# A change to a kernel

A Trainium2 kernel in raw Bass. Each change is traced through the code before it is run; then its result is given, and at the end why.

## The inputs

From the reference program:

~~~python
D_MODEL = 2048
BATCH = 1
SEQ = 512
DEPTH = 1
CHUNK = 64
HEAD_DIM = 64
SWA_Q_HEADS = D_MODEL // 128
SWA_KV_HEADS = SWA_Q_HEADS // 4
SWA_WINDOW = 128
SWA_WINDOW_CHUNKS = SWA_WINDOW // CHUNK
SB_HEADS = D_MODEL // 128
SB_BLOCK = 128
N_MEM = 256
X_HEADS = 4
X_HEAD_DIM = 128
FFN_HIDDEN = -(-8 * D_MODEL // 768) * 256
ROPE_THETA = 10000.0
NORM_EPS = 1e-6
NEG_INF = -1e30
SWA_Q_W = SWA_Q_HEADS * HEAD_DIM
SWA_KV_W = SWA_KV_HEADS * HEAD_DIM
SB_W = SB_HEADS * HEAD_DIM
IN_SPLITS = (SWA_Q_W, SWA_Q_W + SWA_KV_W, SWA_Q_W + 2 * SWA_KV_W,
             SWA_Q_W + 2 * SWA_KV_W + SB_W, SWA_Q_W + 2 * SWA_KV_W + 2 * SB_W)
IN_WIDTH = SWA_Q_W + 2 * SWA_KV_W + 3 * SB_W
kernel_name = "hybrid_swa_sink_stickbreaking_gated_block"
_drawn_inputs = setup_inputs
def setup_inputs(seed: int = 0) -> dict:
    key = jax.random.key(seed)
    ks = jax.random.split(key, 24)
    f32 = jnp.float32
    def w(k, shape, fan_in):
        return jax.random.normal(k, shape, f32) * (fan_in ** -0.5)
    def gain(k, shape):
        return 1.0 + 0.02 * jax.random.normal(k, shape, f32)
    x = jax.random.normal(ks[0], (BATCH, SEQ, D_MODEL), f32)
    mem = jax.random.normal(ks[1], (BATCH, N_MEM, D_MODEL), f32)
    offset = jax.random.randint(ks[2], (BATCH, 1), 0, 4096, dtype=jnp.int32)
    positions = (jnp.arange(SEQ, dtype=jnp.int32)[None, :] + offset).astype(jnp.int32)
    return {
        "x": x,
        "mem": mem,
        "positions": positions,
        "norm_mix_g": gain(ks[3], (DEPTH, D_MODEL)),
        "w_in": w(ks[4], (DEPTH, D_MODEL, IN_WIDTH), D_MODEL),
        "sinks": 0.5 * jax.random.normal(ks[5], (DEPTH, SWA_Q_HEADS), f32),
        "w_branch_a": w(ks[6], (DEPTH, SWA_Q_W, D_MODEL), SWA_Q_W),
        "w_branch_b": w(ks[7], (DEPTH, SB_W, D_MODEL), SB_W),
        "w_gate": w(ks[8], (DEPTH, D_MODEL, 2 * D_MODEL), D_MODEL),
        "b_gate": 0.02 * jax.random.normal(ks[9], (DEPTH, 2 * D_MODEL), f32),
        "w_out": w(ks[10], (DEPTH, D_MODEL, D_MODEL), D_MODEL),
        "norm_cross_g": gain(ks[11], (DEPTH, D_MODEL)),
        "norm_mem_g": gain(ks[12], (DEPTH, D_MODEL)),
        "w_xq": w(ks[13], (DEPTH, D_MODEL, X_HEADS * X_HEAD_DIM), D_MODEL),
        "w_xkv": w(ks[14], (DEPTH, D_MODEL, 2 * X_HEADS * X_HEAD_DIM), D_MODEL),
        "w_xo": w(ks[15], (DEPTH, X_HEADS * X_HEAD_DIM, D_MODEL), X_HEADS * X_HEAD_DIM),
        "norm_ffn_g": gain(ks[16], (DEPTH, D_MODEL)),
        "w_gu": w(ks[17], (DEPTH, D_MODEL, 2 * FFN_HIDDEN), D_MODEL),
        "w_down": w(ks[18], (DEPTH, FFN_HIDDEN, D_MODEL), FFN_HIDDEN),
        "final_norm_g": gain(ks[19], (D_MODEL,)),
    }
def setup_inputs(seed=0):
    import zlib
    import numpy as np
    out = dict(_drawn_inputs(seed))
    spreads = {}
    factors = {'norm_mix_g': 6.066,
     'sinks': 8.0,
     'b_gate': 8.0,
     'norm_cross_g': 8.0,
     'norm_mem_g': 8.0,
     'norm_ffn_g': 4.146,
     'final_norm_g': 2.915}
    for name, (base, spread) in spreads.items():
        noise = np.random.default_rng([zlib.crc32(name.encode()), seed]).standard_normal(out[name].shape)
        drawn = base * np.exp(spread * noise) if base else spread * noise
        out[name] = __import__('jax').numpy.asarray(drawn.astype(out[name].dtype))
    for name, factor in factors.items():
        out[name] = (out[name] * factor).astype(out[name].dtype)
    return out
~~~

## The kernel

This version passes the check below. Parts that the changes do not touch are left out, as marked.

~~~python
import numpy as np
from contextlib import ExitStack, contextmanager
import concourse.bass as bass
from concourse import mybir
P = 128
D = 2048
S = 512
KT = D // P
HD = 64
HALF = HD // 2
SWA_HEADS, SWA_KV = D // 128, D // 128 // 4
SWA_W, KV_W = SWA_HEADS * HD, SWA_KV * HD
# ... lines 13 to 17 left out
FFN = -(-8 * D // 768) * 256
UK = 8
RING = 4
AHEAD = RING - 1
GROUP = 4
GROUPS = FFN // P // GROUP
# ... lines 24 to 37 left out
DIRECT = 2
MIXES = (FFN // P - DIRECT) // 2
MIX_UNITS = 8
U_MIX = U_FFN + 4 * DIRECT
U_DOWN = U_MIX + MIX_UNITS * MIXES
# ... lines 43 to 54 left out
SH = S // 2
PIECES = [(m, slice(0, S)) for m in range(WHOLE)] + [(m, slice(SH * h, SH * (h + 1))) for h in range(2)
# ... lines 57 to 59 left out
SCALED = [(0, 0, 4), (0, 4, 8), (0, 8, 12), (0, 12, 16), (1, 0, 4), (1, 4, 8), (1, 8, 12), (1, 12, 14), (1, 14, 16)]
# ... lines 61 to 69 left out
ROPED_FOR = tuple(max(ROPED.index(f"q{2 * d + 1}"), ROPED.index(f"k{2 * d // 4}")) + 1 for d in range(DUOS))
ROTATED = ((3, 4), (5, 6), (8, 9))
SB_OFF = (0, 512, 1024, 896)
SB_LEN = tuple(S - P * j for j in range(QT))
SB_COLS = sum(SB_LEN)
ROUND = float(3 << 22)
TWO_PI = (6.28125, 0.0019350051879882812, float(2 * np.pi - 6.28125 - 0.0019350051879882812))
PI_DOWN = 3.1415925
MERGED_EARLY = 6
WARMING = 12
B11, B12, B21, B22 = ((slice(UK * k, UK * (k + 1)), slice(S // 2 * t, S // 2 * (t + 1)))
                      for k in range(2) for t in range(2))
# ... lines 82 to 92 stand in the diff
    def at(self, k=0):
        v = self.n + k
        for i, stride in self.loops:
            v = i * stride + v
        return v
    def add(self, k=1):
        self.n += k
@contextmanager
def repeat(eng, times, strides):
    with eng.Fori(0, times) as i:
        began = [(t, t.n, s) for t, s in strides]
# ... lines 104 to 110 left out
def block_kernel(nc, w, xT, xN, memT, params, rope_const, pos, out):
    F32, F32R, BF16, I32 = mybir.dt.float32, mybir.dt.float32r, mybir.dt.bfloat16, mybir.dt.int32
    ALU, ACT, AX = mybir.AluOpType, mybir.ActivationFunctionType, mybir.AxisListType
    ctx = ExitStack()
    with ctx:
        def sb(name, shape, dt, stack=ctx):
            return stack.enter_context(nc.sbuf_tensor(name, shape, dt))
        def sem(name):
            return ctx.enter_context(nc.semaphore(name))
# ... lines 120 to 132 left out
        over_lo, over_hi = (over[:, n, :, :] for n in range(2))
# ... lines 134 to 158 left out
        with ExitStack() as a:
            sb("place_of_t_hi", [P, KT, S], F32, a)
            cg = sb("cg", [P, 2, S], F32, a)
            cu = sb("cu", [P, 2, S], F32, a)
# ... lines 163 to 176 left out
        with ExitStack() as a:
            mem = sb("mem", [P, KT, NM], F32, a)
        with ExitStack() as a:
            kx = sb("kx", [P, XH, NM], F32, a)
            vx = sb("vx", [P, 2, XH * XD], F32, a)
            s_x = sb("s_x", [P, 4, NM], F32, a)
            pt_x = sb("pt_x", [P, 2, S], F32, a)
        gt, sg = cg[:, 0, :], cu[:, 0, :]
        va_t = tuple(pr[0][:, 4 * n:4 * n + 4, :].rearrange("p a b -> p (a b)") for n in range(2))
        pos_t = qa[:, 0:S]
        gate_b, gate_a = (scaled, vt), (pos_t, rb)
# ... lines 188 to 194 stand in the diff
        half_done = sem("half_done")
        acc_free = sem("acc_free")
        par_in, pos_in, mem_in = sem("par_in"), sem("pos_in"), sem("mem_in")
        x_in = [sem(f"x_in{n}") for n in range(KT // X_TILES)]
        const_ready = sem("const_ready")
        x_tokens_in = [sem(f"x_tokens_in{t}") for t in range(QT)]
        token_squared, diag_ready, rstd_in = sem("token_squared"), sem("diag_ready"), sem("rstd_in")
        h_hi, h_lo = sem("h_hi"), sem("h_lo")
        mg_hi, mg_lo = sem("mg_hi"), sem("mg_lo")
        mem_hi, mem_lo = sem("mem_hi"), sem("mem_lo")
        cross_squared, cross_summed = sem("cross_squared"), sem("cross_summed")
# ... lines 206 to 211 left out
        u_ready, a_ready, a_hi_done, a_lo_done = (sem(n) for n in ("u_ready", "a_ready", "a_hi_done", "a_lo_done"))
        o_hi_done = sem("o_hi_done")
        ps_free = sem("ps_free")
        qk_hi_done, qk_lo_done = sem("qk_hi_done"), sem("qk_lo_done")
        tr_done, v_hi_done, va_ready = sem("tr_done"), sem("v_hi_done"), sem("va_ready")
        sig_ready, mix_ready = sem("sig_ready"), sem("mix_ready")
        ang_ready, trig_ready = sem("ang_ready"), sem("trig_ready")
        rot_ready, qa_ready = sem("rot_ready"), sem("qa_ready")
        s_done, max_ready, exp_ready, prob_ready = (sem(n) for n in ("s_done", "max_ready", "exp_ready", "prob_ready"))
        ptr_done, pt_ready = sem("ptr_done"), sem("pt_ready")
        hid_hi, hid_lo = sem("hid_hi"), sem("hid_lo")
# ... lines 223 to 229 stand in the diff
        x_gained, t_made, t_hi_done, t_lo_done = (sem(n) for n in ("x_gained", "t_made", "t_hi_done", "t_lo_done"))
        sums_made = sem("sums_made")
        gated, hid_made, products_read = sem("gated"), sem("hid_made"), sem("products_read")
        products_done = sem("products_done")
        gate_t = nc.dram_tensor("gate_t", (FFN // P // 2, P, 2, S), F32).ap()
        up_t = nc.dram_tensor("up_t", (FFN // P // 2, P, 2, S), F32).ap()
        x_spill = nc.dram_tensor("x_spill", (P, KT, S), F32).ap()
        piece_done, gained = sem("piece_done"), sem("gained")
        out_ready, stored = sem("out_ready"), sem("stored")
        act_step, dve_step = sem("act_step"), sem("dve_step")
# ... lines 240 to 259 left out
        def hid_tile(slot, k):
            return act_tile(UK + GROUP * slot + k)
        def mix_raw(n):
            if n % 4 >= 2:
                return (over_lo, over_hi)[n % 4 - 2][:, 0:UK, SH:S]
            return raw[:, 2 * (n % 4):2 * (n % 4) + 2, :].rearrange("p r (b c) -> p (r b) c", b=4)
        def mix_half(hi, n):
            if n % 3 == 0:
                return (wm_hi if hi else wm_lo)[:]
            ring = (w_hi if hi else w_lo)[:].rearrange("p r (b c) -> p (r b) c", b=4)
            return ring[:, 7 * (n % 3 - 1):7 * (n % 3), :]
        def hid_part(slot, b):
            return slice(UK + GROUP * slot + b, UK + GROUP * slot + b + 2)
        def sig_tmp(b):
            return (cg, cu)[b // 2][:]
# ... lines 275 to 284 stand in the diff
        block = ctx.enter_context(nc.Block())
        @block.sync
        def _(sp):
            def weights(n):
                if n >= RING:
                    sp.wait_ge(lo_done, n - RING + 1)
                sp.dma_start(raw[:, n % RING, :], w[n, :, :]).then_inc(raw_in[n % RING], 16)
            def features(c):
                part = slice(X_TILES * c, X_TILES * (c + 1))
                sp.dma_start(x[:, part, :], xT[:, part, :]).then_inc(x_in[c], 16)
            def tokens(t):
                sp.dma_start(x_tokens[:, t, :], xN[:, t, :]).then_inc(x_tokens_in[t], 16)
# ... lines 297 to 314 left out
            def ring(first, end):
                with sp.Fori(first, end) as i:
                    for s in range(RING):
                        sp.wait_ge(lo_done, i * RING + (s - RING + 1))
                        sp.dma_start(raw[:, s, :], w[i * RING + s, :, :]).then_inc(raw_in[s], 16)
            ring(2, U_OUT // RING + 1)
            sp.wait_ge(unit_done, U_OUT)
            for n in range(U_OUT + RING, U_OUT + 2 * RING):
                for c in range(2 * (n % RING), 2 * (n % RING) + 2):
                    part = slice(X_TILES * c, X_TILES * (c + 1))
                    sp.dma_start(x[:, part, :], xT[:, part, :]).then_inc(x_in[c], 16)
                sp.wait_ge(lo_done, n - RING + 1)
                sp.dma_start(raw[:, n % RING, :], w[n, :, :]).then_inc(raw_in[n % RING], 16)
            sp.wait_ge(mix_ready, KT)
            sp.dma_start(mem[:], memT).then_inc(mem_in, 16)
            ring(U_OUT // RING + 2, U_XO // RING)
            def spill(c):
                part = slice(X_TILES * c, X_TILES * (c + 1))
                sp.wait_ge(acc_free, A_XO + X_TILES * (c + 1))
                sp.dma_start(x_spill[:, part, :], x[:, part, :]).then_inc(x_spilled[c // 2 % 2], 16)
# ... lines 335 to 337 left out
                    spill(n - U_XO - 7)
                if n == U_XO + 13:
                    spill(7)
                    break
            for n in range(U_XO + 14, U_MIX):
                weights(n)
            for n in range(MIX_UNITS * MIXES):
                if n == 2:
                    sp.wait_ge(unit_done, U_MIX - 1)
                elif n != 3:
# ... lines 348 to 360 stand in the diff
                sp.dma_start(x[:, part, :], x_spill[:, part, :]).then_inc(x_back[c], 16)
            def late_weights(n):
                sp.wait_ge(lo_done, U_DOWN - 3 if n < 2 else U_DOWN - 2 if n < 4 else U_DOWN + n - RING + 1)
                sp.dma_start(raw[:, n % RING, :], w[U_DOWN + n, :, :]).then_inc(raw_in[n % RING], 16)
            for n in range(4):
# ... lines 366 to 373 stand in the diff
            for c in range(4, 8):
                x_in_again(c)
            for n in range(5, UNITS - U_DOWN):
                late_weights(n)
                g, at = divmod(n - 5, KT // 2)
                if at == 0 and g and g + 1 < GROUPS:
                    sp.wait_ge(unit_done, U_DOWN + KT // 2 * g)
                    hidden_in(g + 1)
            for n, (h, first, end) in enumerate(SCALED):
                tiles_, cols = slice(first, end), slice(SH * h, SH * (h + 1))
                sp.wait_ge(out_ready, n + 1)
                sp.dma_start(out[tiles_, :, cols].rearrange("m p s -> p m s"), x[:, tiles_, cols]).then_inc(stored, 16)
            sp.wait_ge(stored, 16 * len(SCALED))
        @block.gpsimd
        def _(pool):
            step = Tally()
            def link(ins):
                ins.then_inc(sq_ready, 1)
                step.add()
                pool.wait_ge(sq_ready, step.at())
# ... lines 394 to 404 left out
            def squares(tile, tmp, total):
                link(nc.gpsimd.tensor_tensor(tmp, tile, tile, ALU.mult))
# ... lines 407 to 423 left out
                    .then_inc(cross_summed, 1)
                pool.wait_ge(cross_summed, m + 1)
            for n in range(MIX_UNITS * MIXES):
                part = mix_raw(n)
                pool.wait_ge(mix_in[n % 4], 16 * (n // 4 + 1))
                link(nc.gpsimd.tensor_tensor(part[:, 4, :], part[:, 0, :], part[:, 1, :], ALU.subtract))
                link(nc.gpsimd.tensor_tensor(part[:, 5:7, :], part[:, 0:5:4, :],
                                             part[:, 3:4, :].broadcast_to([P, 2, 2 * P]), ALU.add))
                nc.gpsimd.tensor_tensor(part[:, 7, :], part[:, 2, :], part[:, 6, :], ALU.subtract).then_inc(sums_made, 1)
            for g in range(1, GROUPS):
# ... lines 434 to 440 stand in the diff
        @block.scalar
        def _(act):
            act.dma_start(par[:], params).then_inc(par_in, 16)
            hd, step, pair, out_no, tr = Tally(), Tally(), Tally(), Tally(), Tally()
            def link(ins):
                ins.then_inc(act_step, 1)
                step.add()
                act.wait_ge(act_step, step.at())
            converted = Tally()
            def convert(ahead=RING - 1):
                s = converted.n % RING
                loop = [(i, st // RING) for i, st in converted.loops]
                turn = converted.n // RING + 1 - (MIX_UNITS * MIXES // RING if converted.n >= U_DOWN else 0)
                for i, st in loop:
                    turn = i * st + turn
                act.wait_ge(raw_in[s], turn * 16)
                if converted.loops or converted.n >= RING:
                    act.wait_ge(unit_done, converted.at(-ahead))
                nc.scalar.activation(w_hi[:, s, :], raw[:, s, :], ACT.Copy).then_inc(hi_done, 1)
                converted.add()
            def units(n=1):
                for _ in range(n):
                    convert()
# ... lines 464 to 468 left out
            convert()
# ... lines 470 to 556 left out
            def gates(gate_tiles, first, merge=lambda first, n: None):
                def turn(m):
                    units(2)
                    out_no.add(2)
                    for b in range(2):
                        units(2)
                        sigmoid(gate_tiles[b], m + (b + 2 + first))
# ... lines 564 to 598 left out
            swa = Tally()
# ... lines 600 to 656 left out
            def merged_high(first, n):
                act.wait_ge(unit_done, U_OUT - 2)
                for m in range(first, first + n):
# ... lines 660 to 669 left out
            for half, dst in ((0, act_hi), (1, act2_hi)):
                with repeat(act, 2, [(converted, 4), (out_no, 4)]) as i:
                    for b in range(4):
                        units()
                        x_high(dst[:, i * 4 + b, :], i * 4 + (b + UK * half), G_CROSS)
            act.wait_ge(unit_done, U_X)
            act.wait_ge(mem_in, 16)
            def mem_high(first, n):
                for m in range(first, first + n):
# ... lines 679 to 744 left out
            def store_gate(p):
                act.dma_start(gate_t[p, :, :, :], cg[:]).then_inc(gate_stored, 16)
            def store_up(p):
                act.dma_start(up_t[p, :, :, :], cu[:]).then_inc(up_stored, 16)
            def direct_copy(dst):
                act.wait_ge(unit_done, U_FFN + 2 * (out_no.n - A_FFN + 1))
                out_no.add()
                nc.scalar.activation(dst, acc[(out_no.n - 1) % 2][:], ACT.Copy).then_inc(acc_free, 1)
            def hidden_high(slot, b):
                part = hid_part(slot, b)
                act.wait_ge(hid_mixed, mixed_no.at(1))
                mixed_no.add()
# ... lines 757 to 767 stand in the diff
            x_gain([*range(4), *range(UK, UK + 4)])
            act.wait_ge(x_spilled[1], 64)
            x_gain([*range(4, UK), *range(UK + 4, KT)])
            act.wait_ge(cross_summed, KT)
            direct_copy(cg[:, 0, :])
            units()
            std(4, ps[0], rstd, S)
            nc.scalar.preload_act_table_set("sigmoid_and_others")
            mixed_high(0)
            units()
            mixed_high(1)
            units()
            direct_copy(cu[:, 0, :])
            units()
            mix_convert()
            direct_copy(cg[:, 1, :])
            mix_convert()
            direct_copy(cu[:, 1, :])
            act.wait_ge(acc_free, A_DOWN)
            store_gate(0)
# ... lines 788 to 797 stand in the diff
                    act.wait_ge(products_read, READ_STEPS * (2 * p - 1))
# ... lines 799 to 807 stand in the diff
                    convert(2)
# ... lines 809 to 815 stand in the diff
                    store_up(p)
                if not last:
                    mix_convert(2)
            def group(slot):
                units(2)
                sigmoid_high(slot, 0)
                units(2)
                sigmoid_high(slot, 2)
                units()
                hidden_high(slot, 0)
# ... lines 826 to 838 left out
            def final_std(h):
                cols = slice(SH * h, SH * (h + 1))
# ... lines 841 to 843 left out
            with repeat(act, (GROUPS - 1) // 2, [(converted, KT), (mixed_no, 4), (sig_no, 4)]):
# ... lines 845 to 857 left out
        def _(dve):
            hd, step, pair, out_no, tr, sig = Tally(), Tally(), Tally(), Tally(), Tally(), Tally()
            converted, swa, hid = Tally(), Tally(), Tally()
            def link(ins):
                ins.then_inc(dve_step, 1)
                step.add()
                dve.wait_ge(dve_step, step.at())
            def units(n=1):
                for _ in range(n):
                    s = converted.n % RING
                    dve.wait_ge(hi_done, converted.at(1))
                    nc.vector.tensor_tensor(w_lo[:, s, :], raw[:, s, :], f(w_hi[:, s, :]), ALU.subtract)\
                        .then_inc(lo_done, 1)
                    converted.add()
# ... lines 872 to 875 left out
            unit = Tally()
# ... lines 877 to 880 left out
            def scale_out(dst, k=2):
                unit.add(k)
                dve.wait_ge(unit_done, unit.at())
                nc.vector.tensor_tensor(dst, output()[:], rstd[:], ALU.mult).then_inc(acc_free, 1)
# ... lines 885 to 889 left out
            h = Tally()
            def x_low(dst, hi, m, gain):
                dve.wait_ge(h_hi, h.at(1))
                nc.vector.scalar_tensor_tensor(dst, x[:, m, :], par[:, bass.ds(m + gain, 1)], f(hi),
                                               ALU.mult, ALU.subtract).then_inc(h_lo, 1)
# ... lines 895 to 905 left out
            for t in range(QT):
                last = nc.vector.tensor_scalar(diag[:, P * t:P * (t + 1)], ident[:], token_stat[:, 2, t:t + 1], None,
                                               ALU.mult)
            last.then_inc(diag_ready, 1)
            units(2)
            def z_out(n):
                dve.wait_ge(z_done, hd.at(1 + n))
                nc.vector.scalar_tensor_tensor(zb[n][:], ps[n][:, 0:SB_COLS], HD ** -0.5, sb_mask[:],
                                               ALU.mult, ALU.add).then_inc(zb_ready, 1)
# ... lines 915 to 918 left out
            def running_sum(n):
                dve.wait_ge(p_ready, hd.at(1 + n))
                for at, length in zip(SB_OFF, SB_LEN):
                    cols = slice(at, at + length)
                    last = nc.vector.tensor_tensor_scan(pf[n][:, cols], ones[:, 0:1].broadcast_to([P, length]),
                                                        pf[n][:, cols], 0.0, ALU.mult, ALU.add)
# ... lines 925 to 936 left out
            qk = Tally()
# ... lines 938 to 990 left out
            nc.vector.tensor_tensor(scaled[:], ps[1][:, 0:S], rstd[:], ALU.mult).then_inc(acc_free, 1)
# ... lines 992 to 1004 left out
            mixed = Tally()
            def gates(gate_tiles, first_pass):
                def branches(m, last=False):
                    for b in range(2):
# ... lines 1009 to 1017 left out
                        nc.vector.tensor_tensor(dst if first_pass else g, output()[:], g, ALU.mult)\
# ... lines 1019 to 1041 left out
            def merged_low(first, n):
                for m in range(first, first + n):
# ... lines 1044 to 1049 left out
            link(nc.vector.tensor_scalar(sin_t[:], sin_t[:], rc[:, 0:1], None, ALU.mult))
            link(nc.vector.tensor_scalar(pos_t, sin_t[:], 1 / (2 * np.pi), None, ALU.mult))
            link(nc.vector.tensor_scalar(pos_t, pos_t, ROUND, None, ALU.add))
            link(nc.vector.tensor_scalar(pos_t, pos_t, -ROUND, None, ALU.add))
            for c in TWO_PI:
                link(nc.vector.scalar_tensor_tensor(sin_t[:], pos_t, -c, sin_t[:], ALU.mult, ALU.add))
            link(nc.vector.tensor_scalar(cos_t[:], sin_t[:], np.pi / 2, None, ALU.add))
            link(nc.vector.tensor_scalar(pos_t, cos_t[:], np.pi, -2 * np.pi, ALU.is_gt, ALU.mult))
# ... lines 1058 to 1060 left out
            def rope(r):
# ... lines 1062 to 1072 left out
                link(nc.vector.tensor_tensor(dst, chunks(output()), chunks(cos_t), ALU.mult))
                nc.vector.tensor_tensor(rb[:], rb[:], sin_t[:], ALU.mult).then_inc(acc_free, 1)
# ... lines 1075 to 1080 left out
            def swa_max(d, hf):
# ... lines 1082 to 1087 left out
                for n in range(2):
                    sink = SINK + 2 * d + n
                    last = nc.vector.tensor_scalar(st[:, 0, 4 * n:4 * n + 4], st[:, 0, 4 * n:4 * n + 4],
                                                   HD ** -0.5, par[:, sink:sink + 1], ALU.mult, ALU.max)
                link(last)
                link(nc.vector.tensor_scalar(st[:, 1, :], st[:, 0, :], -1.0, None, ALU.mult))
# ... lines 1094 to 1098 left out
            def swa_prob(d, hf):
# ... lines 1100 to 1103 left out
                nc.vector.tensor_tensor(pr[hf][:], ps[hf][:, 0:2 * S].rearrange("p (b k) -> p b k", b=8),
                                        st[:, 5, :].unsqueeze(2).broadcast_to([P, 8, P]), ALU.mult)\
# ... lines 1106 to 1120 left out
            link(nc.vector.scalar_tensor_tensor(sin_t[:], sin_t[:], rc[:, 1:2], rstd[:], ALU.mult, ALU.mult))
            link(nc.vector.tensor_tensor(cos_t[:], cos_t[:], rstd[:], ALU.mult))
# ... lines 1123 to 1173 left out
            for half, hi, lo in ((0, act_hi, act_lo), (1, act2_hi, act2_lo)):
                with repeat(dve, 2, [(converted, 4), (unit, 4), (out_no, 4), (h, 4)]) as i:
                    for b in range(4):
# ... lines 1177 to 1179 left out
                        add_out(i * 4 + (b + UK * half))
                        x_low(lo[:, i * 4 + b, :], hi[:, i * 4 + b, :], i * 4 + (b + UK * half), G_CROSS)
            def mem_low(first, n):
                for m in range(first, first + n):
                    dve.wait_ge(mem_hi, m + 1)
                    nc.vector.scalar_tensor_tensor(mem_lo_v[:, m, :], mem[:, m, :], par[:, G_MEM + m:G_MEM + m + 1],
                                                   f(mem_hi_v[:, m, :]), ALU.mult, ALU.subtract).then_inc(mem_lo, 1)
# ... lines 1187 to 1193 left out
            def kv_out(dst):
                unit.add(2)
                dve.wait_ge(unit_done, unit.at())
                nc.vector.tensor_tensor(dst, output()[:, 0:NM], mem_stat[:], ALU.mult).then_inc(acc_free, 1)
# ... lines 1198 to 1205 left out
            def x_max(n):
# ... lines 1207 to 1209 left out
                nc.vector.tensor_scalar(stat_x[:, 1, :], stat_x[:, 0, :], -XD ** -0.5, None, ALU.mult)\
                    .then_inc(max_ready, 1)
            def x_prob(n):
                dve.wait_ge(exp_ready, swa.at(1))
                link(nc.vector.reciprocal(stat_x[:, 0, :], stat_x[:, 2, :]))
                nc.vector.tensor_tensor(s_x[:], s_x[:], stat_x[:, 0, :].unsqueeze(2).broadcast_to([P, 4, NM]),
                                        ALU.mult).then_inc(prob_ready, 1)
# ... lines 1217 to 1259 left out
            half = Tally(KT // 2)
            def mixed_sums(c):
                b11, b12, b21, b22 = (x[:, UK * k + 4 * c:UK * k + 4 * c + 4, SH * t:SH * (t + 1)]
# ... lines 1263 to 1273 left out
            def mix_low(n=1):
                for _ in range(n):
                    i = converted.n - U_MIX
                    dve.wait_ge(hi_done, converted.n + 1)
                    nc.vector.tensor_tensor(mix_half(False, i), mix_raw(i)[:, 1:8, :], f(mix_half(True, i)),
                                            ALU.subtract).then_inc(lo_done, 1)
                    converted.add()
            def hidden_low(slot, b):
                part = hid_part(slot, b)
                dve.wait_ge(hid_hi, hid.at(1))
                nc.vector.tensor_tensor(act_lo[:, part, :], over_lo[:, part, :], f(act_hi[:, part, :]), ALU.subtract)\
                    .then_inc(hid_lo, 1)
                hid.add()
            def read_products(g, dst, between=lambda: None):
                n = g % 2
                out = blocks(dst[:])
                def freed(ins):
# ... lines 1291 to 1293 left out
                def half(i, h):
                    return bank(n, i)[:, SH * h:SH * (h + 1)]
                def added(to, base, product, told=link):
                    link(nc.vector.tensor_tensor(to, product(1), base, ALU.add))
                    told(nc.vector.tensor_tensor(to, product(0), to, ALU.add))
                both_tiles = [P, 2, SH]
                dve.wait_ge(products_done, len(TOLD) * g + 1)
                link(nc.vector.tensor_copy(out[:, 1, :], half(0, 1)))
                link(nc.vector.tensor_tensor(out[:, 1, :], half(0, 0), out[:, 1, :], ALU.add))
                dve.wait_ge(products_done, len(TOLD) * g + 2)
                added(out[:, 0:4:3, :], out[:, 1:2, :].broadcast_to(both_tiles), lambda h: two_banks(0, h), freed)
                dve.wait_ge(products_done, len(TOLD) * g + 3)
# ... lines 1306 to 1315 stand in the diff
                if 1 <= i < ALL_DONE - 1 and i != FIRST_DONE - 1:
                    dve.wait_ge(squared, i + 1)
                    if i > 1:
                        dve.wait_ge(squares_added, i - 1 - (i >= FIRST_DONE))
                    cols = PIECES[i][1]
                    nc.vector.tensor_tensor(sq_sum[:, cols], sq_sum[:, cols], square_tmp[i % 2][:, cols], ALU.add)\
                        .then_inc(squares_added, 1)
            def add_piece(i):
                m, cols = PIECES[i]
                dve.wait_ge(piece_done, i - WHOLE + 1)
# ... lines 1326 to 1328 left out
                nc.vector.tensor_tensor(x[:, m, cols], x[:, m, cols], src[:, 0:SH], ALU.add).then_inc(acc_free, 1)
                add_final_square(i - 1)
            def final_rstd(h):
                cols = slice(SH * h, SH * (h + 1))
# ... lines 1333 to 1335 left out
            def final_scale(n):
                h, first, end = SCALED[n]
                tiles_, cols = slice(first, end), slice(SH * h, SH * (h + 1))
                last = max(i for i, (m, part) in enumerate(PIECES) if first <= m < end
                           and part in (slice(0, S), cols))
                dve.wait_ge(gained, last + 1)
                nc.vector.tensor_tensor(x[:, tiles_, cols], x[:, tiles_, cols],
                                        rstd[:, cols].unsqueeze(1).broadcast_to([P, end - first, SH]), ALU.mult)\
                    .then_inc(out_ready, 1)
            def down(m, last=False, first=False, between=lambda: None):
                if not (first and m == 0):
                    units()
                if first:
                    dve.wait_ge(x_back[m // X_TILES], 16)
                dve.wait_ge(half_done, half.at(1))
                add_out(m)
                if last:
                    add_final_square(m - 1)
                between()
                dve.wait_ge(unit_done, unit.at(1))
                add_out(m + 1)
                if last:
                    add_final_square(m)
                unit.add()
                half.add()
                if first and m == 0:
                    units()
            units()
            mixed_sums(0)
            units()
            mixed_sums(1)
            units()
            mixed_low(0)
            units()
            mixed_low(1)
            units()
            unit.add(4 * DIRECT)
            out_no.add(2 * DIRECT)
            mix_low()
# ... lines 1375 to 1406 stand in the diff
                def times_rstd(over_, b, told):
                    tiles_ = over_[:, hid_part(slot, b), :]
                    nc.vector.tensor_tensor(tiles_, tiles_, both, ALU.mult).then_inc(told, 1)
                def next_group(n):
                    if n == 1:
                        dve.wait_ge(hid_in[slot], arrived[slot].at(64))
                        arrived[slot].add(64)
                    if n in (1, 3):
                        times_rstd(over_lo, n - 1, gate_scaled)
                    elif n in (2, 4):
                        times_rstd(over_hi, n - 2, up_scaled)
# ... lines 1418 to 1425 stand in the diff
            middle(0)
            with repeat(dve, (GROUPS - 3) // 2, per_group):
                middle(1)
                middle(0)
            for n in range(WHOLE // 2):
                down(2 * n, last=True)
            for i in range(WHOLE, FIRST_DONE + 1):
                if i == WHOLE + 2:
                    units()
                add_piece(i)
# ... lines 1436 to 1446 left out
        def _(pe):
            u, out_no, hd, tr, swa = Tally(), Tally(), Tally(), Tally(), Tally()
            half, hid = Tally(), Tally()
# ... lines 1450 to 1467 left out
            def two_outputs(ready=None, value=None, tile=act2_tile, banks=None):
                s = u.n % RING
                pe.wait_ge(lo_done, u.at(1))
                order = [(n, k) for n in range(2) for k in range(GROUP)]
                if ready:
                    pe.wait_ge(ready, value)
                    order.remove((0, GROUP - 1))
                    order.insert(GROUP + 1, (0, GROUP - 1))
                dst = {}
                for n, k in order:
# ... lines 1478 to 1481 left out
                    if ready and (n, k) == (0, GROUP - 1):
                        pe.wait_ge(ready, value + 1)
                    ah, al = tile(k)
                    wh, wl = (t[:, s, P * (GROUP * n + k):P * (GROUP * n + k + 1)] for t in (w_hi, w_lo))
                    nc.tensor.matmul(dst[n], wh, ah, start=k == 0, stop=False)
                    nc.tensor.matmul(dst[n], wh, al, start=False, stop=False)
                    last = nc.tensor.matmul(dst[n], wl, ah, start=False, stop=k == GROUP - 1)
                    if k == GROUP - 1:
# ... lines 1490 to 1531 left out
            v_out_no = Tally(4)
# ... lines 1533 to 1538 left out
            def sb_last():
# ... lines 1540 to 1544 left out
                unit(dst, first, True, False)
# ... lines 1546 to 1551 left out
            def sb_body():
# ... lines 1553 to 1557 left out
                unit(dst, first, True, False)
# ... lines 1559 to 1563 left out
                unit(dst, first, True, False)
# ... lines 1565 to 1568 left out
            first, second = ([act_tile(UK * n + k) for k in range(UK)] for n in range(2))
# ... lines 1570 to 1657 left out
            fill = Tally()
            def filler():
                if fill.n % 2 == 0:
                    fill_dst.append(output()[:])
                unit(fill_dst[-1], second if fill.n % 2 else first, fill.n % 2 == 0, fill.n % 2 == 1)
# ... lines 1663 to 1676 left out
            assert fill.n == sum(FILLERS)
# ... lines 1678 to 1685 left out
            for b in range(4):
                unit(output()[:], first, True, True, (lambda k: (mg_lo, k + 1)) if b == 0 else None)
# ... lines 1688 to 1759 left out
            def mix_unit(g, c):
# ... lines 1761 to 1763 left out
                for at, (w_block, kind, (ks, toks)) in enumerate(PRODUCTS):
                    dst = bank(g % 2, at)
                    if c == 0 and g and at in FREED_BY:
                        pe.wait_ge(products_read, READ_STEPS * (g - 1) + FREED_BY[at])
# ... lines 1768 to 1771 left out
                    for j in range(2):
                        last = nc.tensor.matmul(dst[:, SH:S], lo[:, w_block, P * j:P * (j + 1)],
                                                src[:, 1, ks.start + 2 * c + j, toks], start=False,
                                                stop=c == 3 and j == 1)
                    if c == 3 and at in TOLD:
                        last.then_inc(products_done, 1)
                last.then_inc(unit_done, 1)
                u.add()
            def mix_groups():
                for g in range(2 * MIXES):
# ... lines 1782 to 1785 left out
            def down(slot, value, last=False, banks=None):
                pe.wait_ge(hid_lo, value)
                two_outputs(tile=lambda k: hid_tile(slot, k), banks=banks)
                for _ in range((WHOLE if last else KT) // 2 - 1):
                    two_outputs(tile=lambda k: hid_tile(slot, k))
            def final_stat(h):
                cols = slice(SH * h, SH * (h + 1))
# ... lines 1793 to 1798 left out
            def pieces():
                for i in range(WHOLE, ALL_DONE):
# ... lines 1801 to 1813 left out
                    for k in range(GROUP):
                        ah, al = (t[:, cols] for t in hid_tile((GROUPS - 1) % 2, k))
                        wh, wl = (t[:, s, P * (GROUP * b + k):P * (GROUP * b + k + 1)] for t in (w_hi, w_lo))
                        nc.tensor.matmul(dst[:, 0:SH], wh, ah, start=k == 0, stop=False)
                        nc.tensor.matmul(dst[:, 0:SH], wh, al, start=False, stop=False)
                        last = nc.tensor.matmul(dst[:, 0:SH], wl, ah, start=False, stop=k == GROUP - 1)
# ... lines 1820 to 1829 left out
            split = Tally(2)
            down(0, split.at(), banks=(READ_STEPS * (2 * MIXES - 2) + 1, READ_STEPS * (2 * MIXES - 1) + 1))
            split.add(2)
            with repeat(pe, (GROUPS - 3) // 2, [(u, KT), (out_no, 2 * KT), (split, 4)]):
                for slot in (1, 0):
                    down(slot, split.at())
                    split.add(2)
            down(1, split.at())
            split.add(2)
            down(0, split.at(), last=True)
# ... lines 1840 to 1850 left out
def quarters(first, second):
    lower, upper = ([m[D // 2 * k:D // 2 * (k + 1)].reshape(UK // 2, 2, P, P) for m in (first, second)]
# ... lines 1853 to 1860 left out
def gates_and_branches(w_gate, w_branch):
    gates, branches = ([stream(columns(w, m)) for m in range(KT)] for w in (w_gate, w_branch))
    parts = gates[:2]
    for m in range(0, KT, 2):
        parts += branches[m:m + 2] + gates[m + 2:m + 4]
    return parts
def weight_stream(w_in, w_gate, w_a, w_b, w_out, w_xq, w_xkv, w_xo, w_gu, w_down):
# ... lines 1868 to 1870 left out
    parts = [stream(columns(m, 0))[n:n + 1] for n in range(2) for m in (qb, kb, vb)]
    parts += [stream(columns(m, p)) for p in range(1, PAIRS) for m in (qb, kb, vb)]
    parts += gates_and_branches(w_gate[:, D:], w_b)
    parts += [stream(columns(va, 0)), stream(columns(va, 1))]
    parts += [stream(columns({"k": ka, "q": qa}[name[0]], int(name[1]))) for name in ROPED]
    parts += gates_and_branches(w_gate[:, :D], w_a)
    parts += [stream(w_out, True), stream(w_xq[:, :XD]), stream(w_xkv), stream(w_xq[:, XD:]), stream(w_xo)]
    for t in range(DIRECT):
        parts += [stream(columns(w_gu, t)), stream(columns(w_gu, FFN // P + t))]
    for t in range(DIRECT, FFN // P, 2):
        parts += [quarters(columns(w_gu, at + t), columns(w_gu, at + t + 1)) for at in (0, FFN // P)]
    width = GROUP * P
    rows = w_down.reshape(FFN // P // 2, 2 * P, D)[ORDER].reshape(FFN, D)
    parts += [stream(rows[width * g:width * (g + 1)]) for g in range(GROUPS)]
    return np.concatenate(parts)
# ... lines 1886 to 1917 left out
~~~

## The check

Each version is built for the chip and then run in the instruction-level simulator with its race detector on. The run must end, and the outputs must be finite and agree with the reference within bounds. A version can fail by a data race, a semaphore race, a deadlock, NaN or inf, wrong values, a read of memory that it has not written, or a refusal by the build. The simulator fills memory that was never written with NaN and refuses most reads of bytes that still belong to an earlier tile.

## Change 1, to the kernel above

~~~diff
--- before.py
+++ after.py
@@ -82,11 +82,12 @@
 T2, T1, T4, T3 = B11, B12, B21, B22
 W11, W12, W22, S3, S1, S2, S4 = range(7)
 PRODUCTS = ((W11, "b", B11), (W12, "b", B21), (S2, "t", T2), (S1, "t", T1), (S3, "t", T3), (S4, "b", B22), (W22, "t", T4))
-READ_STEPS = 4
-FREED_BY = {1: 1, 3: 2, 5: 3, 6: 4}
-TOLD = (0, 2, 4, 5)
-INLINE = 2
-ORDER = [*range(1, MIXES + 1), 0]
+READ_STEPS = 3
+FREED_BY = {1: 1, 3: 2, 5: 3}
+TOLD = (0, 2, 4)
+INLINE = 10, 11
+ORDER = [*INLINE, *(p for p in range(1, MIXES + 1) if p not in INLINE), 0]
+UPS_STORED = [1 + sum(q not in INLINE for q in range(1, p + 1)) for p in range(MIXES + 1)]
 class Tally:
     def __init__(self, n=0):
         self.n, self.loops = n, []
@@ -188,7 +189,8 @@
         diag = sq_sum
         square_tmp = (gt, sg)
         acc = [ctx.enter_context(nc.psum_tensor(f"acc{n}", [P, S], F32)) for n in range(2)]
-        ps = [ctx.enter_context(nc.psum_tensor(f"ps{n}", [P, 3 * S], F32)) for n in range(2)]
+        both_ps = ctx.enter_context(nc.psum_tensor("ps", [P, 6 * S], F32))
+        ps = [both_ps[:, 3 * S * n:3 * S * (n + 1)] for n in range(2)]
         raw_in = [sem(f"raw_in{n}") for n in range(RING)]
         hi_done, lo_done = sem("hi_done"), sem("lo_done")
         unit_done = sem("unit_done")
@@ -223,7 +225,7 @@
         gate_stored, up_stored = sem("gate_stored"), sem("up_stored")
         mix_in = [sem(f"mix_in{n}") for n in range(4)]
         gate_scaled, up_scaled, sig_made, hid_mixed = (sem(n) for n in ("gate_scaled", "up_scaled", "sig_made", "hid_mixed"))
-        direct_out = sem("direct_out")
+        hid_in_first = [sem(f"hid_in_first{n}") for n in range(2)]
         hid_in = [sem(f"hid_in{n}") for n in range(2)]
         x_spilled = [sem(f"x_spilled{n}") for n in range(2)]
         x_back = [sem(f"x_back{n}") for n in range(KT // X_TILES)]
@@ -275,10 +277,9 @@
         def bank(n, i):
             if i == 0:
                 return acc[n][:]
-            t, b = ((0, 0), (0, 1), (1, 0), (1, 1), (0, 2), (1, 2))[i - 1]
-            return ps[t][:, S * b:S * (b + 1)]
+            return both_ps[:, S * (i - 1):S * i]
         def two_banks(t, h):
-            return ps[t][:, 0:2 * S].rearrange("p (a s) -> p a s", a=2)[:, :, SH * h:SH * (h + 1)]
+            return both_ps[:, 2 * S * t:2 * S * (t + 1)].rearrange("p (a s) -> p a s", a=2)[:, :, SH * h:SH * (h + 1)]
         def swa_rows(d, hf, n):
             rows, bank = slice(HD * n, HD * n + HD), slice(S * n, S * (n + 1))
             return (rows, slice(2 * d, 2 * d + 2), slice(2 * P * hf, 2 * P * (hf + 1))), (rows, bank)
@@ -348,13 +349,13 @@
                     sp.wait_ge(lo_done, U_MIX + (-2, 0)[n] if n < 2 else U_MIX + n - 3)
                 sp.dma_start(mix_raw(n)[:, 0:4, :], w[U_MIX + n, :, :].rearrange("p (b c) -> p b c", b=4))\
                     .then_inc(mix_in[n % 4], 16)
-            def hidden_in(g):
-                for b in range(0, GROUP, 2):
+            def hidden_in(g, parts=range(0, GROUP, 2)):
+                for b in parts:
                     p = ORDER[2 * g + b // 2]
                     sp.wait_ge(gate_stored, 16 * (p + 1))
-                    sp.dma_start(over_lo[:, hid_part(g % 2, b), :], gate_t[p, :, :, :]).then_inc(hid_in[g % 2], 16)
+                    sp.dma_start(over_lo[:, hid_part(g % 2, b), :], gate_t[p, :, :, :]).then_inc(hid_in[g % 2] if g else hid_in_first[b // 2], 16)
                     if g:
-                        sp.wait_ge(up_stored, 16 * (p - INLINE + 1 if p else 1))
+                        sp.wait_ge(up_stored, 16 * UPS_STORED[p])
                         sp.dma_start(over_hi[:, hid_part(g % 2, b), :], up_t[p, :, :, :]).then_inc(hid_in[g % 2], 16)
             def x_in_again(c):
                 part = slice(X_TILES * c, X_TILES * (c + 1))
@@ -366,8 +367,8 @@
                 late_weights(n)
             for c in range(4):
                 sp.wait_ge(unit_done, U_DOWN - 3 + c)
-                if c == 1:
-                    hidden_in(0)
+                if c < 2:
+                    hidden_in(0, [2 * c])
                 x_in_again(c)
             hidden_in(1)
             late_weights(4)
@@ -434,7 +435,7 @@
                 for b in range(0, GROUP, 2):
                     tiles_ = hid_part(g % 2, b)
                     hidden = over_lo[:, tiles_, :]
-                    pool.wait_ge(sig_made, INLINE + 2 * (g - 1) + b // 2 + 1)
+                    pool.wait_ge(sig_made, len(INLINE) + 2 * (g - 1) + b // 2 + 1)
                     link(nc.gpsimd.tensor_tensor(hidden, hidden, sig_tmp(b), ALU.mult))
                     pool.wait_ge(up_scaled, 2 * (g - 1) + b // 2 + 1)
                     nc.gpsimd.tensor_tensor(hidden, hidden, over_hi[:, tiles_, :], ALU.mult).then_inc(hid_mixed, 1)
@@ -757,11 +758,11 @@
                 nc.scalar.activation(act_hi[:, part, :], over_lo[:, part, :], ACT.Copy).then_inc(hid_hi, 1)
             def sigmoid_high(slot, b):
                 act.wait_ge(gate_stored, 16 * (MIXES + 1))
-                act.wait_ge(up_stored, 16 * (MIXES - INLINE + 1))
+                act.wait_ge(up_stored, 16 * UPS_STORED[MIXES])
                 act.wait_ge(gate_scaled, sig_no.at(1))
                 nc.scalar.activation(sig_tmp(b), over_lo[:, hid_part(slot, b), :], ACT.Sigmoid).then_inc(sig_made, 1)
                 sig_no.add()
-            mixed_no, sig_no = Tally(), Tally(INLINE)
+            mixed_no, sig_no = Tally(), Tally(len(INLINE))
             units()
             act.wait_ge(h_lo, 3 * KT)
             act.wait_ge(x_spilled[0], 64)
@@ -788,10 +789,10 @@
             store_up(0)
             mix_convert(3)
             for p in range(1, MIXES + 1):
-                inline, last = p <= INLINE, p == MIXES
+                inline, last = p in INLINE, p == MIXES
                 mix_convert()
                 if inline:
-                    act.wait_ge(gate_scaled, p)
+                    act.wait_ge(gate_scaled, INLINE.index(p) + 1)
                     nc.scalar.activation(cu[:], cg[:], ACT.Sigmoid).then_inc(sig_made, 1)
                 mix_convert()
                 if not inline:
@@ -799,9 +800,10 @@
                     store_gate(p)
                 if last:
                     mix_convert()
-                    convert(1)
-                    act.wait_ge(hid_in[0], 32)
                     for b in range(0, GROUP, 2):
+                        if b:
+                            convert(1)
+                        act.wait_ge(hid_in_first[b // 2], 16)
                         nc.scalar.activation(act_hi[:, hid_part(0, b), :], over_lo[:, hid_part(0, b), :], ACT.Copy)\
                             .then_inc(hid_hi, 1)
                     convert(1)
@@ -809,7 +811,7 @@
                 else:
                     mix_convert(4)
                 if inline:
-                    act.wait_ge(hid_made, p)
+                    act.wait_ge(hid_made, INLINE.index(p) + 1)
                     store_gate(p)
                 else:
                     act.wait_ge(products_read, READ_STEPS * 2 * p)
@@ -1306,10 +1308,8 @@
                 added(out[:, 1:3, :], out[:, 3:4, :].broadcast_to(both_tiles), lambda h: two_banks(1, h))
                 added(out[:, 3, :], out[:, 2, :], lambda h: half(3, h), freed)
                 between()
-                dve.wait_ge(products_done, len(TOLD) * g + 4)
-                added(out[:, 1, :], out[:, 1, :], lambda h: half(5, h), freed)
                 dve.wait_ge(unit_done, U_MIX + 4 * (g + 1))
-                added(out[:, 2, :], out[:, 2, :], lambda h: half(6, h), freed)
+                added(out[:, 1:3, :], out[:, 1:3, :], lambda h: two_banks(2, h), freed)
             read = Tally()
             both = rstd[:].unsqueeze(1).broadcast_to([P, 2, S])
             def add_final_square(i):
@@ -1375,32 +1375,33 @@
             rstd_of(4, rstd, S)
             mix_low(4)
             for p in range(1, MIXES + 1):
-                inline, last = p <= INLINE, p == MIXES
+                inline, last = p in INLINE, p == MIXES
                 dve.wait_ge(gate_stored, 16 * p)
                 read_products(2 * p - 2, cg)
                 mix_low()
                 if inline:
-                    dve.wait_ge(up_stored, 16)
+                    dve.wait_ge(up_stored, 16 * UPS_STORED[p - 1])
                     nc.vector.tensor_tensor(cg[:], cg[:], both, ALU.mult).then_inc(gate_scaled, 1)
                 mix_low()
                 if inline:
-                    dve.wait_ge(sig_made, p)
+                    dve.wait_ge(sig_made, INLINE.index(p) + 1)
                     link(nc.vector.tensor_tensor(cg[:], cg[:], cu[:], ALU.mult))
-                    link(nc.vector.tensor_tensor(cg[:], cg[:], both, ALU.mult))
                 mix_low()
                 if last:
+                    hidden_low(0, 0)
                     units()
-                    hidden_low(0, 0)
                     hidden_low(0, 2)
                 else:
                     mix_low()
-                dve.wait_ge(up_stored, 16 * (max(0, p - INLINE - 1) + 1))
+                dve.wait_ge(up_stored, 16 * UPS_STORED[p - 1])
                 read_products(2 * p - 1, cu, units if last else lambda: None)
                 if inline:
-                    nc.vector.tensor_tensor(cg[:], cg[:], cu[:], ALU.mult).then_inc(hid_made, 1)
-                if last:
-                    units()
-                else:
+                    mix_low()
+                    link(nc.vector.tensor_tensor(cg[:], cg[:], cu[:], ALU.mult))
+                    mix_low()
+                    nc.vector.tensor_tensor(cg[:], cg[:], both, ALU.mult).then_inc(hid_made, 1)
+                    mix_low(2)
+                elif not last:
                     mix_low(4)
             unit.add(MIX_UNITS * MIXES)
             def middle(slot, first=False):
@@ -1418,8 +1419,8 @@
                     elif n in (5, 6):
                         hidden_low(slot, 2 * (n - 5))
                 for n in range(KT // 2):
-                    down(2 * n, first=first, between=lambda: next_group(n))
-            arrived = Tally(32), Tally()
+                    down(2 * n, first=first, between=units if first and n == 0 else lambda: next_group(n))
+            arrived = Tally(), Tally()
             per_group = [(converted, KT), (unit, KT), (out_no, 2 * KT), (half, KT), (hid, GROUP), (arrived[0], 64),
                          (arrived[1], 64)]
             middle(1, True)
~~~

### Trace

Step 1. Hunks in order.
- Constants: READ_STEPS 3, FREED_BY {1,3,5}, TOLD (0,2,4), INLINE = (10, 11), new ORDER and UPS_STORED.
- PSUM: one `both_ps` of 6 banks, with `ps` as two slices of it.
- Semaphores: `direct_out` goes and `hid_in_first[2]` comes.
- `bank` and `two_banks` are renumbered.
- SP: `hidden_in(g, parts)`, new up counts, and group 0 loaded in two parts at c=0 and c=1.
- Pool and ACT: `len(INLINE)`, `UPS_STORED[MIXES]`, and inline tests by membership.
- ACT, last pass: the b=0 copy comes before the first `convert(1)`.
- `read_products`: two tail adds become one two-bank add.
- DVE pass loop: reordered; the `arrived` base is 0; one `units` moves into the first `down`.

Step 2. Sizes. FFN = 5632, giving 44 tiles, GROUPS 11 and MIXES 21. ORDER is 10, 11, 1..9, 12..21, 0: 22 entries, each once. Group 0 is the inline pairs (10, 11), group 1 is (1, 2), group 10 is (21, 0). `weight_stream` permutes the rows of `w_down` with the same ORDER, so weights and hidden tiles stay matched.

Step 3. Do the up counts name the right stores? UPS_STORED[0]=1, [9]=10, [10]=[11]=10, [12]=11, [21]=20. ACT issues `store_up(0)` and one for each of 19 non-inline passes, 20 in all. `sigmoid_high` waits 16*20 and gate 16*22, and 22 gate stores exist. The Trainium skill's DMA page warns that two DMAs in flight on one semaphore blur intermediate counts. Here DVE waits `up_stored, 16 * UPS_STORED[p - 1]` before refilling `cu`, and `gate_stored, 16 * p` before refilling `cg`; the next store follows that refill, so only one store per semaphore is in flight.

Step 4. PSUM map. acc takes 2 banks and both_ps 6: eight in all. `bank(n, i)` is columns S*(i-1), and `two_banks(t)` covers products 2t+1 and 2t+2: (1,2), (3,4), (5,6). The old tail did out1 += product 5 and out2 += product 6. The new `added(out[:, 1:3, :], out[:, 1:3, :], two_banks(2, h), freed)` does both. Each add has one PSUM and one SBUF input, which is legal for VectorE.

Step 5. Can PE overwrite a bank still being read? For g=1, c=0, PE waits for products_read 1, 2 and 3 at products 1, 3 and 5. Product 2 follows step 1's release (banks 1, 2), product 4 step 2's (3, 4), product 6 step 3's (5, 6). Middle, g=20: 58..60; last, g=41: 121..123, the steps of reading group 40. Product 0 alternates acc and is read before step 1. The TOLD waits are 3g+1..3g+3; the last add waits for all four units through `unit_done`. The first down banks wait for 121 and 124, the first releases of groups 40 and 41, correct for acc[0] and acc[1]. No read overlaps a write in a bank.

Step 6. Inline pass p=10. DVE reads group 18 into `cg`, waits up_stored 160, scales, and gate_scaled becomes 1. ACT waits for 1 and writes the sigmoid to `cu`; the last `cu` store (p=9) is already waited for through DVE. DVE waits sig_made 1, does cg*cu with link, and later reads group 19 into `cu`. The result is gate·r·sig·up·r, the same factors with the final `both` moved. The link separates the two final multiplies, and hid_made is on the last. p=11 uses indices 2 and 2; its sigmoid overwrites `cu` only after DVE's linked read. Pass 12 waits UPS_STORED[11]=10, already met. `sig_no` and Pool continue from 2.

Step 7. Do the moved `mix_low` calls stall? Both engines enter pass p with 8p-3 conversions. ACT makes 1+1+4 before waiting for hid_made, then 2. DVE makes four before read 2p-1, then a fifth and sixth before hid_made, then two: exactly the six ACT has issued. Group 2p-1 needs 8p lows, and 8p+1 exist by then. A sixth conversion three units behind needs only group 2p-1's units, which need the read of 2p-2, made at the start of the pass. DVE's count per inline pass remains 8. The last pass ends at 168 on both.

Step 8. Is the first half of group 0 loaded too early? At c=0 SP waits unit_done U_DOWN-3, so unit c=0 of group 41 is complete, and writes over_lo tiles 8 and 9. Printed PE code reads `ks.start + 2 * c + j`, so half 8:16 uses tiles 8, 9 in unit 0 and 10, 11 in unit 1. The second load writes 10 and 11 after U_DOWN-2. `mix_raw` uses only tiles 0:8. ACT's b=0 copy and DVE's b=0 low part, into act tiles 8:10, follow that load. The remaining matmuls of the unit are in left-out lines; the printed index gives the same tile progression.

Step 9. Order at the end of mixing. ACT: copy b=0, convert, copy b=2, convert, `convert(2)`. DVE: hidden_low b=0, units, hidden_low b=2, read 41 with units between, then the third units inside the first `down`. hid_hi and hi_done match this order. Could SP starve ACT? SP's late weights 0..3 wait for lo_done U_DOWN-3 and U_DOWN-2, both before DVE's hidden_low, then PE's unit 0, whose 168 mix lows exist. No cycle.

Step 10. First down. DVE now waits half_done before converting low U_DOWN+2. PE's first down unit needs lo U_DOWN+1, hid_lo 2 and released banks, none of which is the moved conversion. `next_group(0)` does nothing, so replacing it by units loses nothing. Converted lows: 2+2+7 = 11, as in 3+1+7 earlier; later passes keep their lead.

Step 11. Arrival counts. hid_in[0] no longer receives group 0's 32. Group 1 fills hid_in[1] with 4*16 = 64; group 2 gives hid_in[0] its first 64. `arrived = Tally(), Tally()` matches. Each hid_in_first gets one DMA and a wait of 16.

Step 12. Other names. `direct_out` has no printed user. `ps[n]` is now an access pattern; every printed use indexes it. Left-out final statistic and piece lines may use `bank` beside `ps`; their mapping cannot be checked here.

Step 13. No printed line gives a fault. The riskiest new access is the early load of over_lo tiles 8:10 with the act copy behind it; `sp.wait_ge(unit_done, U_DOWN - 3 + c)` closes it, given the tile order of the products. Should something fail, a race there or in the unseen end phase over the renumbered banks comes first. The forecast is a pass.

Verdict before the run: it passes the check (chance of passing: 82 in 100).

### Result

The version passed the check. It also gave the right result on a Trainium2 chip.

## Why change 1 passed

A near version failed with a semaphore race:

~~~text
SemaphoreRace: Activation (I-4278) waits for semaphore $186 hid_in0 >= 16, which can be met by SP (I-578) (incremented it to 16) and also by SP (I-582) (incremented it to 32): on hardware the wait may pass after either.
~~~

From that version to this one:

~~~diff
--- before.py
+++ after.py
@@ -226,5 +226,5 @@
         mix_in = [sem(f"mix_in{n}") for n in range(4)]
         gate_scaled, up_scaled, sig_made, hid_mixed = (sem(n) for n in ("gate_scaled", "up_scaled", "sig_made", "hid_mixed"))
-        direct_out = sem("direct_out")
+        hid_in_first = [sem(f"hid_in_first{n}") for n in range(2)]
         hid_in = [sem(f"hid_in{n}") for n in range(2)]
         x_spilled = [sem(f"x_spilled{n}") for n in range(2)]
@@ -354,5 +354,5 @@
                     p = ORDER[2 * g + b // 2]
                     sp.wait_ge(gate_stored, 16 * (p + 1))
-                    sp.dma_start(over_lo[:, hid_part(g % 2, b), :], gate_t[p, :, :, :]).then_inc(hid_in[g % 2], 16)
+                    sp.dma_start(over_lo[:, hid_part(g % 2, b), :], gate_t[p, :, :, :]).then_inc(hid_in[g % 2] if g else hid_in_first[b // 2], 16)
                     if g:
                         sp.wait_ge(up_stored, 16 * UPS_STORED[p])
@@ -804,5 +804,5 @@
                         if b:
                             convert(1)
-                        act.wait_ge(hid_in[0], 8 * b + 16)
+                        act.wait_ge(hid_in_first[b // 2], 16)
                         nc.scalar.activation(act_hi[:, hid_part(0, b), :], over_lo[:, hid_part(0, b), :], ACT.Copy)\
                             .then_inc(hid_hi, 1)
@@ -1421,5 +1421,5 @@
                 for n in range(KT // 2):
                     down(2 * n, first=first, between=units if first and n == 0 else lambda: next_group(n))
-            arrived = Tally(32), Tally()
+            arrived = Tally(), Tally()
             per_group = [(converted, KT), (unit, KT), (out_no, 2 * KT), (half, KT), (hid, GROUP), (arrived[0], 64),
                          (arrived[1], 64)]
~~~

The easiest place to break was group 0's load, whose two DMAs `if c < 2: hidden_in(0, [2 * c])` now issues separately, at c=0 and c=1. SP holds the second only for `unit_done` and `gate_stored`; printed lines never make it wait for the first to land or for ACT's wait on it, so both can be in flight.

In the near version both raised `hid_in[0]`, and ACT waited `8 * b + 16`: 16, then 32. The message shows that wait for 16 met by I-578 (to 16) or I-582 (to 32). The rule is in the message and on the skill's DMA page: two in-flight DMAs on one semaphore can fill each other's count, so 16 does not show that the first landed. ACT could then copy `over_lo` tiles 8:10 too early; that was not run on a chip.

Here `hid_in_first[b // 2]` gives each DMA its own semaphore, and 16 is the full count of one transfer. `hid_in[0]` first counts group 2's 64, so `arrived` starts at `Tally()`. The kernel before the change waited once, `hid_in[0], 32`, for both, which needs every increment.

The other risk, PE overwriting a renumbered bank that DVE still reads, is closed during mixing by `FREED_BY = {1: 1, 3: 2, 5: 3}`: each release covers one adjacent pair.

The trace in hindsight. The forecast was right. Step 11 decided it: "Each hid_in_first gets one DMA and a wait of 16", with the hazard already stated in step 3 for the stores. The weighing named the early load as riskiest, not this semaphore split.

Step 12 is false in "every printed use indexes it": `std(4, ps[0], rstd, S)` hands `ps[0]` over whole. The pass shows that this use is accepted.

Recounted and right: 22 entries in `ORDER`, 20 up stores, releases 121 and 124, 168 conversions, 11 converted lows.

Step 7 rests partly on the unprinted body of `mix_convert`, step 8 on an assumed tile order for the remaining matmuls. The simulator's pass settles these, and step 12's doubt about the end phase, for the simulated run.

To carry over. When one load is split so that a consumer can start on the first part, check whether both DMAs can be in flight on one semaphore. If so, a wait for the first part's count does not show that it landed; either each gets its own semaphore, and later counts on the old one are rebased, or the second is ordered after the first has landed or after the wait.
